# A change to a kernel

A Trainium2 kernel in raw Bass for eight cores. Each change is traced through the code before it is run; then its result is given, and at the end why.

## The inputs

From the reference program:

~~~python
D_MODEL = 2048
BATCH = 2
SEQ = 4096
DEPTH = 1
HEAD_DIM = 128
HEADS_PER_GROUP = 8
DILATED_GROUPS = ((128, 1), (512, 4), (2048, 16))
N_ATTN_GROUPS = len(DILATED_GROUPS)
ATTN_QKV = N_ATTN_GROUPS * HEADS_PER_GROUP * HEAD_DIM
ATTN_OUT = HEADS_PER_GROUP * HEAD_DIM
BLK = 128
ROPE_THETA = 500000.0
ROT_DIM = HEAD_DIM // 4
POOL_SIZES = (2, 4, 8, 16)
POOL_WIDTH = D_MODEL // 2
POOL_GROUP = POOL_WIDTH // len(POOL_SIZES)
IN_COLS = 3 * ATTN_QKV + ATTN_OUT + 2 * POOL_WIDTH + 2 * D_MODEL
NORM_EPS = 1e-6
kernel_name = "hybrid_dilated_attn_pool_gated_merge"
def setup_inputs(seed: int = 0) -> dict:
    key = jax.random.key(seed)
    ks = jax.random.split(key, 12)
    f = jnp.float32
    x = jax.random.normal(ks[0], (BATCH, SEQ, D_MODEL), f)
    norm_gain = 1.0 + 0.02 * jax.random.normal(ks[1], (D_MODEL,), f)
    w_in = jax.random.normal(ks[2], (D_MODEL, IN_COLS), f) * D_MODEL ** -0.5
    b_gates = 0.02 * jax.random.normal(ks[3], (2 * D_MODEL,), f)
    q_norm_gain = 1.0 + 0.02 * jax.random.normal(ks[4], (HEAD_DIM,), f)
    k_norm_gain = 1.0 + 0.02 * jax.random.normal(ks[5], (HEAD_DIM,), f)
    pool_maps = jax.random.normal(ks[6], (len(POOL_SIZES), POOL_GROUP, POOL_GROUP), f) * POOL_GROUP ** -0.5
    pool_scale = 1.0 + 0.1 * jax.random.normal(ks[7], (POOL_WIDTH,), f)
    w_branch_attn = jax.random.normal(ks[8], (ATTN_OUT, D_MODEL), f) * ATTN_OUT ** -0.5
    w_branch_pool = jax.random.normal(ks[9], (POOL_WIDTH, D_MODEL), f) * POOL_WIDTH ** -0.5
    w_out = jax.random.normal(ks[10], (D_MODEL, D_MODEL), f) * D_MODEL ** -0.5
    return {"x": x, "norm_gain": norm_gain, "w_in": w_in, "b_gates": b_gates,
            "q_norm_gain": q_norm_gain, "k_norm_gain": k_norm_gain,
            "pool_maps": pool_maps, "pool_scale": pool_scale,
            "w_branch_attn": w_branch_attn, "w_branch_pool": w_branch_pool, "w_out": w_out}
~~~

## The kernel

This version passes the check below. Parts that the changes do not touch are left out, as marked.

~~~python
from collections import defaultdict, namedtuple
from contextlib import ExitStack
import numpy as np
import ml_dtypes
import concourse.bass as bass
import concourse.mybir as mybir
from concourse.bass_utils import run_bass_kernel_spmd
F32 = mybir.dt.float32
BF16 = mybir.dt.bfloat16
AF = mybir.ActivationFunctionType
ALU = mybir.AluOpType
D = 2048
KC = 16
W0 = 512
SEQ = 4096
EPS = 1e-6
NHEAD = 8
SQ128 = float(np.sqrt(128.0))
BQ, BK, BV, BZA, BU, BZP, BG = 0, 24, 48, 72, 80, 88, 96
C_QG, C_KG, C_PS, C_BG, C_IC, C_GN, C_QH, C_KH = 0, 1, 2, 10, 42, 106, 122, 123
NCST = 124
# ... lines 22 to 33 left out
WROW = {k: i for i, k in enumerate(weight_rows())}
def cut(a, b, most=512):
    k = -(-(b - a) // most)
    step = -(-(b - a) // (16 * k)) * 16
# ... lines 38 to 44 stand in the diff
        self.own = own
        self.halo = []
# ... lines 47 to 50 left out
        assert r in (0, 16)
        self.nh = len(self.halo)
        self.size = [hl * (b - a) for a, b in self.halo] + [m for _, m in self.own]
# ... lines 54 to 56 left out
        self.nx = late + n
        self.nvst = NVST if hl == 128 else NVST - 1
        self.hp = -(-16 * hl // self.nx)
        self.ntab = max(self.nx + n, 2 * n + 16 * hl)
        self.stat = stat
        self.masks = _masks(self)
def _masks(kd):
# ... lines 64 to 66 left out
    full = np.concatenate([prev, cur, cur, prev], axis=1)
# ... lines 68 to 75 left out
    if kd.late:
        halo = ((k < kd.hl) & (k >= kd.hl + m - 128)).astype(np.float32)
# ... lines 78 to 89 left out
    out["mix"] = w
# ... lines 91 to 98 stand in the diff
        3: (spread(29, 33, 8), 34, spread(35, 39, 16)),
        4: (spread(46, 49, 8), 50, spread(51, 55, 16)),
# ... lines 101 to 111 left out
NOUT = max(kd.n for kd in KINDS)
XCOLS = max(kd.xcols for kd in KINDS)
NTB = max(kd.ntab for kd in KINDS)
# ... lines 115 to 120 stand in the diff
        self.limit = (nc.sbuf_usable_end - self.base) // 32 * 32
        o = 0
        self.cst, o = self.put(nc, "cst", o, [128, NCST + 4], F32)
        self.pshalf, o = self.put(nc, "pshalf", o, [128, 8], F32)
        self.halfb, o = self.put(nc, "halfb", o, [128, 32], F32)
# ... lines 126 to 132 stand in the diff
            t, o = self.put(nc, f"xs{i}", o, [128, 2 * W0], F32)
            self.xs.append(t)
    def put(self, nc, name, o, shape, dt):
        n = int(np.prod(shape[1:])) * (2 if dt == BF16 else 4)
        return nc.alloc_sbuf_tensor_at("s_" + name, shape, dt, offset=self.base + o), o + n
def layout(nc, kd, com):
# ... lines 139 to 146 stand in the diff
        return nc.alloc_sbuf_tensor_at("s_" + kd.name + name, shape, dt, offset=base + off), up(off + n)
    def many(name, k, off, shape, dt):
        ts = []
        for i in range(k):
            t, off = one(f"{name}{i}", off, shape, dt)
            ts.append(t)
        return ts, off
    o = com.end
    M.sq, o = many("sq", 2, o, [128, 512], BF16)
    M.rr, o = many("rr", 2, o, [128, 512], F32)
    HW = 16 + n_
    o_hO = o
    M.hO, o = one("hO", o, [128, KC, HW], BF16)
# ... lines 160 to 192 stand in the diff
    NV0 = M.NV0 = -(-n_ // 128) + (1 if LATE else 0)
    NV1 = M.NV1 = -(-(kd.nx // 4) // 128)
    VTW = M.VTW = max(128 * NV0, 512 * NV1, 128 * (NV2 - (16 if NH else 0)))
    K0W, K1W = 128 * NV0, 512 * NV1
    M.kw = (K0W, K1W, K2W)
    o = X
    M.NUM, o = one("NUM", o, [128, n_], F32)
    M.DEN, o = one("DEN", o, [128, n_], F32)
    M.sz, o = one("sz", o, [128, n_], F32)
    M.ez, o = many("ez", 2, o, [128, 512], F32)
    o_pT = X
    M.E, o = many("E", 4, o, [128, 512], BF16)
# ... lines 205 to 210 stand in the diff
        M.tabb, o = one("tabb", o, [128, 2, kd.ntab], BF16)
        M.rotb, o = one("rotb", o, [128, kd.nx], BF16)
        M.qS, o = many("qS", 4, o, [128, n_], BF16)
        return o
    kS, vS = [None] * 3, [None] * 3
    M.kS, M.vS = kS, vS
    def keys0(o):
        kS[0], o = many("kS0", 2, o, [128, K0W], BF16)
        return o
# ... lines 220 to 227 stand in the diff
        kS[2], o = many("k2", 2, o, [128, K2W], BF16)
        vS[2], o = many("v2", 2, o, [128, NV2, 128], BF16)
        return o
# ... lines 231 to 243 stand in the diff
    M.aT, o = one("aT", o, [128, NHEAD, n_], BF16)
# ... lines 245 to 262 stand in the diff
    M.u0, o = many("u0", 2, o_hL if LATE else M.o_vT, [128, UW], F32)
    M.ue, o = many("ue", 1, o, [128, UW], F32)
# ... lines 265 to 267 left out
    M.pm, o_tz = one("pmw", o, [128, KC * 128], BF16)
    M.pT, o = one("pT", o_pT, [128, 8, n_], BF16)
    M.mT, o = one("mT", o, [128, KC, n_], BF16)
    assert o <= o_dT
    M.dfix, _ = one("dfix", o_d, [128, 16], F32)
    M.xr, o = many("xr", 4, o_dT, [128, 512], F32)
    M.ob, o = many("ob", 3, o, [128, 512], F32)
    omax = max(m for _, m in kd.own)
# ... lines 276 to 282 stand in the diff
    out, order = [], []
# ... lines 284 to 311 left out
        for what, g, key, sp in units:
# ... lines 313 to 337 left out
def jobs_of(kd, g, M):
    n_, NH, HL = kd.n, kd.nh, kd.hl
# ... lines 340 to 344 left out
        mm = [(kb[0], qa[0], 0, n0), (kb[2], qb[0], n0, n1), (kb[1], qall, 256, n0 + n1)]
# ... lines 346 to 415 left out
    else:
        for r0 in range(0, 16, 6):
            rs = range(r0, min(16, r0 + 6))
            mm = [(lambda ks, r=r: ks[:, r:n_:16], lambda qs, r=r: qs[:, C16 * r:C16 * r + C16], C16 * (r - r0), C16)
# ... lines 420 to 428 left out
class Plan:
    def __init__(self, kd, M):
        self.kd, self.M = kd, M
        raw, self.worder = stream(kd)
# ... lines 433 to 438 stand in the diff
            if what in "KVQ":
# ... lines 440 to 462 left out
        assert [self.qk_at[s] for s in sorted(self.qk_at)] == list(range(len(self.jobs)))
# ... lines 464 to 470 left out
        for h in range(NHEAD):
            s = self.job_slot[self.unit_jobs[3 * h + 2] - 1]
            self.round_at[s + 1] = h
            for m in range(nown):
# ... lines 475 to 484 stand in the diff
            for j, s in enumerate(a):
# ... lines 486 to 494 left out
        rings = {"h": [0, 1, 2, 4, 5, 6, 7], "a": [0, 1, 2, 7], "b": [4], "n": [5, 6], "c": [4, 5, 6, 3]}
# ... lines 496 to 510 stand in the diff
                self.norm_at[len(self.norm) - 1] = o
# ... lines 512 to 518 left out
                    self.nu[j.grp] = turn("n")
            if 0 < s <= self.NP and raw[s - 1][0] == "P":
                self.zp[s - 1] = len(self.map)
                self.map[s - 1] = turn("n")
            if s in self.stat_at:
                self.stat[self.stat_at[s]] = bank(3)
        self.rope_at, self.ropes = defaultdict(list), {}
# ... lines 526 to 532 stand in the diff
                    part = s - begin[3 * h + 1] - 1
# ... lines 534 to 551 left out
        self.xval = {}
        for c in range(self.chunks):
# ... lines 554 to 560 stand in the diff
        self.last_sc = max(self.sc_at)
# ... lines 562 to 574 left out
        return k if k < self.first16 else (k - self.first16) % 8
# ... lines 576 to 582 stand in the diff
# ... lines 583 to 589 left out
        self.cst, self.msk, self.tab, self.pm = sem("cst_landed"), sem("msk_landed"), ring("tab_landed", 2), sem("pm_landed")
# ... lines 591 to 594 left out
        self.ones, self.con, self.clr, self.vz = sem("ones_set"), sem("consts_made"), sem("pads_cleared"), sem("vst_cleared")
        self.ga, self.gd = sem("gain_act"), sem("gain_dve")
        self.sqx, self.acc, self.stat = sem("x_squared"), sem("x_summed"), sem("x_sum_spread")
        self.rsl, self.rs, self.sc, self.late, self.halo = (
            sem("rms_log"), sem("rms_made"), sem("x_scaled"), sem("late_copied"), sem("pool_halo_set"))
        self.mm, self.hs, self.qk, self.pv, self.mp = (
            sem("projected"), sem("head_summed"), sem("scored"), sem("weighted"), sem("mapped"))
        self.bank = ring("bank_empty", 8)
# ... lines 603 to 606 left out
def pe_program(t, K):
    kd, M, P, s, ps = K.kd, K.M, K.P, K.s, K.ps
# ... lines 609 to 624 stand in the diff
        t.wait_ge(s.acc, 7 + 8 * c)
        if c == 0:
            t.wait_ge(s.ones, 1)
            t.matmul(ps[b][:, 0:m], lhsT=M.onesf[:], rhs=M.acc[:, 0:m], start=True, stop=False)
            t.matmul(ps[b][:, 0:m], lhsT=M.onesf[:], rhs=M.acc[:, m:2 * m], start=False, stop=True).then_inc(s.stat, 1)
        else:
            t.wait_ge(s.bank[b], use)
            t.matmul(ps[b][:, 0:m], lhsT=M.onesf[:], rhs=M.acc[:, 0:m], start=True, stop=True).then_inc(s.stat, 1)
    def head_sum(q):
# ... lines 634 to 636 left out
        if i == 0:
            t.wait_ge(s.ones, 2)
        if use:
# ... lines 640 to 646 stand in the diff
            t.matmul(ps[b][:, 0:n], lhsT=M.ones[:], rhs=sq, start=True, stop=True).then_inc(s.hs, 1)
    def scores(j):
        J = P.jobs[j]
# ... lines 650 to 659 left out
        mm = J.job["mm"]
# ... lines 661 to 664 left out
    def weighted(j):
        J = P.jobs[j]
# ... lines 667 to 688 left out
    def pool_map(q):
# ... lines 690 to 698 left out
        t.matmul(ps[b][:, 0:n], lhsT=pmv[:, 2 * gq, 128 * half:128 * half + 128], rhs=M.dT[:, 2 * gq, t0:t0 + n],
# ... lines 700 to 712 stand in the diff
# ... lines 713 to 717 left out
            wt = M.w[P.wslot(p.w)]
# ... lines 719 to 728 left out
            if p.what == "O" and p.i == 0:
                t.wait_ge(s.mT, nown * (KC - 1) + p.m + 1)
            if a < 0 and "late" not in have_x:
                have_x.add("late")
                t.wait_ge(s.late, 16 + 4 * (NH - 1))
# ... lines 734 to 740 stand in the diff
# ... lines 741 to 766 left out
        if q in P.pv_at:
# ... lines 768 to 776 stand in the diff
    NH, nown, n_ = kd.nh, len(kd.own), kd.n
    late = kd.late
    nz = ng = 0
    spilled = [0, 0]
    def square_x(c, j):
        m2 = 2 * kd.pitch[c]
# ... lines 783 to 790 stand in the diff
            if j > len(ts):
                e.wait_ge(s.acc, K.add_no(c, j - len(ts)))
            e.activation(out=ts[(j - 1) % len(ts)][:, 0:m2], in_=xv, func=AF.Square).then_inc(s.sqx, 1)
    def rms(c):
        m = kd.pitch[c]
# ... lines 796 to 804 stand in the diff
            e.wait_ge(s.rsl, 1)
        else:
            e.activation(out=rt[:, 0:m], in_=ps[b][:, 0:m], func=AF.Ln, bias=float(D * EPS)).then_inc(s.bank[b], 1)
            e.wait_ge(s.bank[b], use + 1)
        e.activation(out=rt[:, 0:m], in_=rt[:, 0:m], func=AF.Exp, scale=-0.5).then_inc(s.rs, 1)
    def square_head(q):
# ... lines 811 to 814 left out
        e.wait_ge(s.mm, q + 1)
        e.activation(out=M.sq[i % 2][:, 0:p.n], in_=ps[p.bank][:, 0:p.n], func=AF.Square).then_inc(s.sq, 1)
# ... lines 817 to 823 stand in the diff
            e.wait_ge(s.bank[ob], full)
        e.wait_ge(s.hs, i + 1)
        e.activation(out=rr[:, 0:n], in_=ps[b][:, 0:n], func=AF.Ln,
                     bias=0.0 if raw else float(128 * EPS)).then_inc(s.bank[b], 1)
# ... lines 828 to 837 left out
        dst, src = K.halo_view(p)
# ... lines 839 to 841 left out
        b, full = P.freed(q)
# ... lines 843 to 861 left out
        dst, src = K.value_view(p)
# ... lines 863 to 878 left out
    def exps(j):
        J = P.jobs[j]
# ... lines 881 to 887 left out
    def take_first(j):
        J = P.jobs[j]
# ... lines 890 to 922 left out
    def merge_gate(q):
        nonlocal ng
        p = P.pieces[q]
        if ng >= M.NTG:
            o = P.pieces[P.gat[ng - M.NTG]]
            e.wait_ge(s.mT, o.i * nown + o.m + 1)
        e.wait_ge(s.mm, q + 1)
        col = KC * p.g + p.i
# ... lines 931 to 944 stand in the diff
        if w in ("k", "K", "Q"):
# ... lines 946 to 952 stand in the diff
        elif w == "U":
# ... lines 954 to 956 left out
        elif w == "G":
# ... lines 958 to 964 stand in the diff
        for o in P.sums_at.get(q, ()):
# ... lines 966 to 972 left out
def dve_program(v, K):
    kd, M, P, s, ps = K.kd, K.M, K.P, K.s, K.ps
    NH, nown, n_ = kd.nh, len(kd.own), kd.n
    late = kd.late
    nclr = npl = nes = 0
    rope_no = 0
    def add_x(c, j):
        m2 = 2 * kd.pitch[c]
        no = K.add_no(c, j)
        ts = K.square_tiles(c)
        v.wait_ge(s.sqx, 8 * c + j + 1)
        if no > 1:
            v.wait_ge(s.acc, no - 1)
        v.tensor_tensor(out=M.acc[:, 0:m2], in0=M.acc[:, 0:m2], in1=ts[(j - 1) % len(ts)][:, 0:m2],
                        op=ALU.add).then_inc(s.acc, 1)
        if j == 7 and c:
            m = m2 // 2
            v.wait_ge(s.acc, no)
            v.tensor_tensor(out=M.acc[:, 0:m], in0=M.acc[:, 0:m], in1=M.acc[:, m:m2], op=ALU.add).then_inc(s.acc, 1)
    def scale_x(c, kc):
        m, pt = kd.size[c], kd.pitch[c]
        xv = M.xs[P.xpos(c, kc // 2)][:, pt * (kc % 2):pt * (kc % 2) + m]
        if kc == 0:
            v.wait_ge(s.rs, c + 1)
            if NH and c < NH and c >= 3:
                done = (0,) if c == 3 else (1, 2)
                v.wait_ge(s.mm, 1 + max(q for q, p in enumerate(P.pieces) if p.what in "vk" and p.m in done))
                v.wait_ge(s.late, 16 if c == 3 else 24)
            if NH and c == NH:
                v.wait_ge(s.late, 16)
                v.wait_ge(s.sc, P.scn[(2, KC - 1)])
                v.wait_ge(s.bank[P.pieces[NHEAD - 1].bank], P.pieces[NHEAD - 1].use + 1)
        if c < NH:
            dst = M.hT[c][:, kc, :]
        else:
            a = kd.own[c - NH][0]
            dst = M.hO[:, kc, 16 + a:16 + a + m]
        v.scalar_tensor_tensor(out=dst, in0=xv, scalar=M.gsc[:, kc:kc + 1], in1=K.rms_tile(c)[:, 0:m], op0=ALU.mult,
                               op1=ALU.mult).then_inc(s.sc, 1)
    def late_raw(k):
# ... lines 1013 to 1018 left out
        v.tensor_tensor(out=M.hL[:, k, r0:r1, :], in0=cutv(M.hT[0][:, k, :]), in1=cutv(M.rsb0[:, 0:kd.size[0]]),
                        op=ALU.mult).then_inc(s.late, 1)
    def late_copy(c):
        r0, r1 = kd.halo[c]
        v.wait_ge(s.sc, P.scn[(c, KC - 1)])
# ... lines 1024 to 1029 stand in the diff
        no = P.vno[q]
        if kd.hl < 128:
            v.wait_ge(s.vz, kd.nvst)
# ... lines 1033 to 1036 left out
        dst, src = K.halo_view(p)
        v.tensor_tensor(out=dst(M.vst[no % kd.nvst]), in0=src(ps[p.bank][:, 0:n]), in1=src(M.rsb0[:, 0:n]),
                        op=ALU.mult).then_inc(s.bank[p.bank], 1)
    def normed(q):
# ... lines 1041 to 1044 left out
        if p.what == "k":
# ... lines 1046 to 1048 left out
            dst, col = M.kst[no % NKST][:, 0:n], C_KH
        else:
# ... lines 1051 to 1057 left out
            if p.what == "K":
                col = C_KH if p.g == 2 else C_KG
                back = (128, 512, 0)[p.g] if late else 0
# ... lines 1061 to 1067 stand in the diff
            else:
                col = C_QH if p.g == 2 else C_QG
                r = (1, 4, 16)[p.g]
                dst = M.qS[u % 4][:, p.a:p.a + n]
                if r > 1:
                    dst = M.qS[u % 4][:].rearrange("p (r l) -> p r l", r=r)[:, :, p.a // r:(p.a + n) // r]
# ... lines 1074 to 1115 left out
    def masks(j):
        nonlocal nes
        J = P.jobs[j]
# ... lines 1119 to 1127 left out
        dst, src = J.job["sum"]
# ... lines 1129 to 1147 left out
    def take(j):
        J = P.jobs[j]
# ... lines 1150 to 1221 left out
    def merge(q):
# ... lines 1223 to 1226 left out
        b, full = P.freed(P.gat[gates[p.g]])
# ... lines 1228 to 1231 left out
        if p.g:
            for o in (q - 1, q):
                b, full = P.freed(o)
                v.wait_ge(s.bank[b], full)
            v.tensor_tensor(out=M.mT[:, p.i, a:a + n], in0=tg[0], in1=tg[1], op=ALU.add).then_inc(s.mT, 1)
    def output(q):
# ... lines 1238 to 1242 left out
        v.wait_ge(s.mm, q + 1)
        v.scalar_tensor_tensor(out=M.ob[k % 3][:, 0:p.n], in0=ps[p.bank][:, 0:p.n], scalar=0.5, in1=M.xr[k % 4][:, 0:p.n],
                               op0=ALU.mult, op1=ALU.add).then_inc(s.bank[p.bank], 1)
# ... lines 1246 to 1267 stand in the diff
        if q in P.evac_at and P.jobs[P.evac_at[q]].u % 3:
# ... lines 1269 to 1271 left out
        if q in P.fin_dve:
# ... lines 1273 to 1278 stand in the diff
        for c, kc in P.sc_at.get(q, ()):
# ... lines 1280 to 1299 left out
            output(q - 1)
# ... lines 1301 to 1306 stand in the diff
                v.wait_ge(s.ks[k], P.ks_end[k])
# ... lines 1308 to 1311 left out
        for key in P.rope_at.get(q, ()):
            rope(key)
def pool_program(g, K):
    kd, M, P, s = K.kd, K.M, K.P, K.s
    NH = kd.nh
    if NH and kd.hl < 128:
# ... lines 1318 to 1326 stand in the diff
        g.dma_start(out=M.w[sl].rearrange("p k n -> p (k n)"), in_=K.wst[WROW[key]]).then_inc(s.w[sl], 16)
        if k == P.first16 + 12:
            if NH:
                g.wait_ge(s.late, 16 + 4 * (NH - 1))
# ... lines 1331 to 1340 left out
def sp_program(e, K):
    kd, M, P, s = K.kd, K.M, K.P, K.s
    NH, nown, n_ = kd.nh, len(kd.own), kd.n
    def load_x(c, j):
# ... lines 1345 to 1357 stand in the diff
        e.dma_start(out=M.msk[:, 0:nm], in_=K.msk_d[:, 0:nm]).then_inc(s.msk, 16)
        for i, w in enumerate((kd.nx + n_, 2 * n_ + 16 * kd.hl)):
            e.dma_start(out=M.tabb[64 * i:64 * i + 64, :, 0:w], in_=K.tabb_d[64 * i:64 * i + 64, :, 0:w]).then_inc(s.tab[i], 16)
    def turn(u):
# ... lines 1362 to 1366 left out
        for q in P.tensor[("V", u)]:
            b, full = P.freed(q)
# ... lines 1369 to 1371 left out
    def halo_back(h):
        if h >= 2:
            e.wait_ge(s.pv, P.unit_jobs[3 * h - 4])
        e.dma_start(out=M.kS[2][h % 2][:, 0:16 * kd.hl], in_=K.k2d[h, :, 0:16 * kd.hl]).then_inc(s.lk[h % 2], 16)
        e.dma_start_transpose(out=M.vS[2][h % 2][:, 0:16, :], in_=K.v2d[h]).then_inc(s.lv[h % 2], 16)
# ... lines 1377 to 1384 stand in the diff
    tables()
    if NH:
        e.wait_ge(s.mm, P.ns1)
# ... lines 1388 to 1403 left out
        off = kd.xoff[NH + m] + kd.pitch[NH + m] * eb
# ... lines 1405 to 1411 left out
    last = 16 * nown
# ... lines 1413 to 1415 left out
        b, full = P.freed(P.oat[k])
# ... lines 1417 to 1422 left out
class Kernel:
    def __init__(self, nc, kd, T, ps, s, com):
        self.kd, self.ps, self.s = kd, ps, s
        M = self.M = layout(nc, kd, com)
        M.cst, M.pshalf, M.halfb, M.gsc, M.ones, M.onesf = com.cst, com.pshalf, com.halfb, com.gsc, com.ones, com.onesf
        self.P = Plan(kd, M)
        self.xc, self.wst, self.pm_d, self.msk_d, self.tabb_d, self.out_d, self.k2d, self.v2d = (
            T[k] for k in ("xc", "wst", "pm", "msk", "tabb", "out", "k2d", "v2d"))
# ... lines 1431 to 1456 stand in the diff
        w = 128 * (r1 - r0)
# ... lines 1458 to 1461 left out
    def value_view(self, p):
        kd, M = self.kd, self.M
        a, n, g = p.a, p.n, p.g
        back = (128, 512, 0)[g] if kd.late else 0
        if g == 0:
            if a >= 0:
                return (lambda t: t[:, back + a:back + a + n]), (lambda q: q)
            return (lambda t: t[:, back + a:back + a + n].rearrange("p (l r) -> p l r", r=16),
                    lambda q: q.rearrange("p (r l) -> p l r", r=16))
        r = 4 if g == 1 else (8 if kd.nh else 16)
        wd = 128 * M.NV1 if g == 1 else 128
        tv = lambda t: t[:, 0:r * wd].rearrange("p (r l) -> p r l", r=r)[:, :, (back + a) // r:(back + a + n) // r]
        if a >= 0:
            return tv, (lambda q: q.rearrange("p (l r) -> p r l", r=r))
        return (lambda t: tv(t).rearrange("p s (l q) -> p s l q", q=16 // r),
                lambda q: q.rearrange("p (q s l) -> p s l q", q=16 // r, s=r))
# ... lines 1478 to 1485 left out
def build_program():
    nc = bass.Bass("TRN2", target_bir_lowering=False)
    T = {}
# ... lines 1489 to 1494 stand in the diff
    T["tabb"] = nc.dram_tensor("tabb", [128, 2, NTB], BF16, kind="ExternalInput").ap()
    T["out"] = nc.dram_tensor("out", [16, 128, NOUT], F32, kind="ExternalOutput").ap()
    T["k2d"] = nc.dram_tensor("k2d", [NHEAD, 128, 2048], BF16, kind="Internal").ap()
    T["v2d"] = nc.dram_tensor("v2d", [NHEAD, 128, 2048], BF16, kind="Internal").ap()
    with ExitStack() as es:
        s = Sems(nc, es)
# ... lines 1501 to 1508 stand in the diff
                with eng.If(r == 1):
                    program(eng, kinds[1])
            with eng.If(r == 0):
                program(eng, kinds[0])
# ... lines 1513 to 1536 stand in the diff
    ang = (pos[None, :].astype(np.float32) * inv[:, None].astype(np.float32)).astype(np.float64)
# ... lines 1538 to 1556 left out
    for (kind, n), row in WROW.items():
# ... lines 1558 to 1571 left out
def kernel(x, norm_gain, w_in, b_gates, q_norm_gain, k_norm_gain, pool_maps, pool_scale,
# ... lines 1573 to 1579 left out
    wst = _stream(w_in, w_ba, w_bp, w_o)
    pm = np.ascontiguousarray(pmaps.reshape(4, 2, 128, 256).transpose(2, 0, 1, 3).reshape(128, KC * 128))
    bf = ml_dtypes.bfloat16
    in_maps = []
    for core in range(8):
        b, k = CORES[core]
        kd = KINDS[k]
# ... lines 1587 to 1591 left out
        nh = len(toks)
        toks += [own[a:a + m] for a, m in kd.own]
        xc = np.zeros((128, XCOLS), np.float32)
# ... lines 1595 to 1599 left out
        halo = np.concatenate(toks[0:nh]) if nh else own[0:0]
# ... lines 1601 to 1607 left out
        cst = np.zeros((128, NCST), np.float32)
# ... lines 1609 to 1615 left out
        for gq in range(4):
            kk = 2 ** (gq + 1)
# ... lines 1618 to 1624 stand in the diff
# ... lines 1625 to 1628 left out
~~~

## The check

Each version is built for the chip and then run in the instruction-level simulator with its race detector on. The run must end, and the outputs must be finite and agree with the reference within bounds. A version can fail by a data race, a semaphore race, a deadlock, NaN or inf, wrong values, a read of memory that it has not written, or a refusal by the build. The simulator fills memory that was never written with NaN and refuses most reads of bytes that still belong to an earlier tile. The race detector takes semaphore waits and drains, with what follows from them, as order. Queue order serves between TensorE's matmuls and transposes, except in the row-tile case below; on another engine it does not order a compute instruction's write after an earlier compute instruction's read, whatever the distance. It also counts as data races, when nothing orders them, two engines on one PSUM bank and 32-partition quadrant, reads included; two matmuls from different row tiles of one tiling mode into one bank and quadrant; and two Pool instructions in which different Q7 cores both read or both write the same 16 partitions, the cores being counted from each operand's start partition. A wait on an engine's compute instruction covers its earlier compute instructions. Most reads of SBUF or PSUM bytes last written under another tensor's name are refused, padding included.

## Change 1, to the kernel above

~~~diff
--- before.py
+++ after.py
@@ -38,7 +38,8 @@
     return [(c, min(step, b - c)) for c in range(a, b, step)]
 def spread(lo, hi, n):
     return [lo + i * (hi - lo) // n for i in range(n)]
-NVST, NKST = 7, 6
+NVST, NKST = 7, 5
+FIRST = 4
 class Kind:
     def __init__(self, name, n, late, hl, halo, own, stat):
         self.name, self.n, self.late, self.hl = name, n, late, hl
@@ -91,8 +92,9 @@
     return out
 KINDS = [
     Kind("a", 1200, 0, 0, [], [(0, 512), (512, 352), (864, 336)], {
-        1: (spread(3, 5, 8), 4, spread(5, 7, 16)),
-        2: (spread(8, 11, 8), 11, spread(12, 14, 16))}),
+        0: ([], 0, spread(1, 6, 16)),
+        1: (spread(4, 7, 8), 6, spread(7, 8, 16)),
+        2: (spread(9, 12, 8), 12, spread(13, 15, 16))}),
     Kind("b", 1008, 512, 75, [6, 3, 3, 4], cut(0, 1008), {
         1: (spread(11, 13, 8), 13, spread(14, 16, 16)),
         2: (spread(20, 23, 8), 24, spread(25, 29, 16)),
@@ -115,6 +117,11 @@
 NMSK = 512 * max(len(kd.masks) for kd in KINDS)
 class Bag:
     pass
+def up32(o):
+    return (o + 31) // 32 * 32
+def halo_rooms(kd):
+    sz = [up32(2 * KC * k) for k in kd.size[0:kd.nh]] + [0] * (5 - kd.nh)
+    return max(sz[0], sz[3]), max(sz[1] + sz[2], sz[4])
 class Common:
     def __init__(self, nc):
         self.base = (nc.sbuf_base + 63) // 64 * 64
@@ -126,7 +133,20 @@
         self.gsc, o = self.put(nc, "gsc", o, [128, 16], F32)
         self.ones, o = self.put(nc, "ones", o, [128, 128], BF16)
         self.onesf, o = self.put(nc, "onesf", o, [128, 128], F32)
-        self.end = (o + 31) // 32 * 32
+        self.end = up32(o)
+        halo = [kd for kd in KINDS if kd.nh]
+        self.ow = self.end + 6144 + max(up32(2 * KC * (16 + kd.n)) + up32(2 * KC * kd.late) for kd in halo)
+        self.w = []
+        for i in range(FIRST):
+            t, _ = self.put(nc, f"wf{i}", self.ow + 4096 * i, [128, KC, 128], BF16)
+            self.w.append(t)
+        o = self.ow + 16 * 4096 + NKST * 1024
+        self.o_hR = max(o + kd.nvst * (1536 if kd.hl < 128 else 1024) + halo_rooms(kd)[1] for kd in halo)
+        self.hR, o = self.put(nc, "hR", self.o_hR, [128, KC, W0], BF16)
+        self.sqf, o = self.put(nc, "sqf", o, [128, 2 * W0], F32)
+        self.acc, o = self.put(nc, "acc", o, [128, 2 * W0], F32)
+        self.o_acc_end = o
+        self.sqfx, _ = self.put(nc, "sqfx", self.o_hR - 14400, [128, 2 * W0], F32)
         o = self.top = self.limit - 8 * 8 * W0
         self.xs = []
         for i in range(8):
@@ -139,8 +159,7 @@
     n_, LATE, HL, NH = kd.n, kd.late, kd.hl, kd.nh
     base, limit = com.base, com.limit
     M = Bag()
-    def up(o):
-        return (o + 31) // 32 * 32
+    up = up32
     def one(name, off, shape, dt):
         n = int(np.prod(shape[1:])) * (2 if dt == BF16 else 4)
         assert off % 32 == 0 and off + n <= limit, (kd.name, name, off, n, limit)
@@ -160,33 +179,33 @@
     o_hL = o_hend = o
     if LATE:
         M.hL, o = one("hL", o, [128, KC, 16, LATE // 16], BF16)
-    OW = o
-    M.w = []
-    for hf in range(2 if NH else 1):
-        wt, o = one(f"w{hf}", OW + 32768 * hf, [128, 8 * KC * 128], BF16)
-        M.w += [wt[:, 2048 * i:2048 * i + 2048].rearrange("p (k n) -> p k n", n=128) for i in range(8)]
-    X = OW + 8 * 4096
+    OW = com.ow
+    M.w = list(com.w)
+    if NH:
+        t, o = many("w", 12, OW + 4096 * FIRST, [128, KC, 128], BF16)
+        X = OW + 8 * 4096
+    else:
+        t, o = many("wl", 2, o_hend, [128, KC, 128], BF16)
+        assert o <= OW
+        r, o = many("w", 2, OW + 4096 * FIRST, [128, KC, 128], BF16)
+        t, X = t + r, o
+    M.w += t
     M.xs = list(com.xs)
-    o_x = o
+    M.hR, M.acc = com.hR, com.acc
+    M.sqf = [com.sqf]
     if NH:
         M.kst, o = many("kst", NKST, o, [128, 512], BF16)
         M.vst, o = many("vst", kd.nvst, o, [128, 768 if HL < 128 else 512], BF16)
-        M.erow, o = one("erow", o, [1, W0], BF16)
-        o_hT = o
-        sz = lambda c: up(2 * KC * kd.size[c]) if c < NH else 0
-        hA, hB = max(sz(0), sz(3)), max(sz(1) + sz(2), sz(4))
-        offs = [o_hT, o_hT + hA, o_hT + hA + sz(1), o_hT, o_hT + hA]
-        M.hT = [one(f"hT{c}", offs[c], [128, KC, kd.size[c]], BF16)[0] for c in range(NH)]
-        o = o_hT + hA + hB
+        assert o + halo_rooms(kd)[1] <= com.o_hR
+        offs = [0, o, o + up(2 * KC * kd.size[1]), com.o_hR, o]
+        M.hT = [com.hR[:, :, 0:kd.size[0]]]
+        M.hT += [one(f"hT{c}", offs[c], [128, KC, kd.size[c]], BF16)[0] for c in range(1, NH)]
         x1, off = many("xt", 8, o_hO, [128, 2 * kd.size[1]], F32)
         M.xs += x1
         M.rsb0, off = one("rsb_0", off, [128, W0], F32)
+        M.erow, off = one("erow", off, [1, W0], BF16)
         assert off <= o_hend
-        o_sqf = o
-        M.sqf, o = one("sqf", o, [128, 2 * W0], F32)
-        M.sqfx, _ = one("sqfx", o_hT + hA, [128, 2 * W0], F32)
-        M.acc, o = one("acc", o, [128, 2 * W0], F32)
-        M.rsb, o = many("rsb", 2, o, [128, W0], F32)
+        M.rsb, o = many("rsb", 2, com.o_acc_end, [128, W0], F32)
         assert o <= com.top, (kd.name, o, com.top)
     K2W = 16 * HL + (1024 if NH else n_)
     NV2 = (16 if NH else 0) + (8 if NH else 16)
@@ -205,6 +224,7 @@
     M.Es, o = many("Es", 2, o, [128, 256], BF16)
     M.S16, o = one("S16", o, [128, n_], BF16)
     def early(o):
+        M.o_msk = o
         M.msk, o = one("msk", o, [128, 512 * len(kd.masks)], BF16)
         M.o_vT = o
         M.vT, o = many("vT", 2, o, [128, VTW], BF16)
@@ -220,8 +240,10 @@
     def values0(o):
         vS[0], o = many("v0", 2, o, [128, NV0, 128], BF16)
         return o
-    def group1(o):
+    def keys1(o):
         kS[1], o = many("kS1", 2, o, [128, K1W], BF16)
+        return o
+    def values1(o):
         vS[1], o = many("v1", 2, o, [128, 4 * NV1, 128], BF16)
         return o
     def group2(o):
@@ -231,13 +253,12 @@
     if NH:
         o = group2(o)
         o = o_dT = max(o, up(o_pT + 16 * n_) + 32 * n_)
-        o = values0(group1(o))
+        o = values0(values1(keys1(o)))
         o = max(o, up(o_dT + 16 * n_) + 64)
     else:
         o = early(o)
         o = o_dT = max(o, up(o_pT + 16 * n_) + 32 * n_)
-        o = values0(keys0(o))
-        o = group1(o)
+        o = values1(values0(keys1(keys0(o))))
         o_k2 = o
         o = group2(o)
     o_aT = o
@@ -245,18 +266,18 @@
     if NH:
         need = 1024 * len(kd.masks) + 4 * VTW + 4 * kd.ntab + 2 * kd.nx + 8 * n_ + 4 * K0W + 64
         o_top = (limit - need) // 32 * 32
-        assert o_top >= max(o, o_sqf), (kd.name, o_top, o, o_sqf)
+        assert o_top >= max(o, com.o_hR + 16384), (kd.name, o_top, o)
         o = keys0(early(o_top))
     o_end2 = o
     if not NH:
-        x1, off = many("xt", 5, o_k2, [128, 2 * kd.size[1]], F32)
-        assert off <= com.top
+        x1, off = many("xt", 3, X, [128, 2 * kd.size[1]], F32)
         M.xs += x1
-        M.sqf, off = one("sqf", X, [128, 2 * W0], F32)
-        M.sqfx, off = one("sqfx", off, [128, 2 * W0], F32)
-        M.acc, off = one("acc", off, [128, 2 * W0], F32)
+        t, off = one("sqfy", off, [128, 2 * W0], F32)
+        M.sqf.append(t)
+        M.rsb0, off = one("rsb_0", off, [128, W0], F32)
         M.rsb, off = many("rsb", 2, off, [128, W0], F32)
-        assert off <= M.o_vT
+        M.erow, off = one("erow", off, [1, W0], BF16)
+        assert off <= M.o_msk
     UW = M.UW = 16 + n_
     M.dT, o_d = one("dT", o_dT, [128, 8, n_], BF16)
     assert o_d + 64 <= (o_aT if NH else o_k2)
@@ -276,7 +297,6 @@
     M.NTG = 2 * len(kd.own) + 1
     M.tz, o = many("tz", 2, o_tz if NH else o_k2, [128, omax], F32)
     M.tg, o = many("tg", M.NTG, o if NH else o_end2, [128, omax], F32)
-    M.ends = (o_hT + hA + hB if NH else 0, o_end2, o_aT, M.o_vT, o_tz, o_k2 if not NH else o_top)
     return M
 Piece = namedtuple("Piece", "what i g m a n w bank use")
 def stream(kd):
@@ -433,6 +453,8 @@
         nown = len(kd.own)
         self.NP = len(raw)
         self.ns1 = sum(r[0] in "vk" for r in raw)
+        self.nfirst = self.ns1 if kd.nh else 7 * nown
+        self.raw = {s for s, r in enumerate(raw[0:self.nfirst]) if r[3] == 0}
         self.last = {}
         begin = {}
         for s, (what, i, g, m, a, n, w) in enumerate(raw):
@@ -475,10 +497,11 @@
                 self.den_at[s + 2 + m].append((h, m))
                 self.inv_at[s + 3 + m].append((h, m))
             self.fin_dve[s + 3 + nown] = h
-        self.sums_at = defaultdict(list)
+        self.sums_at, sum_of = defaultdict(list), {}
         for s, r in enumerate(raw):
             if r[0] in "kKQ":
-                self.sums_at[s + (2 if r[0] == "k" else 1)].append(s)
+                sum_of[s] = s + (2 if s < self.nfirst else 1)
+                self.sums_at[sum_of[s]].append(s)
         self.stat_at = {v[1]: c for c, v in kd.stat.items()}
         self.sq_at, self.sc_at = defaultdict(list), defaultdict(list)
         for c, (a, _, b) in kd.stat.items():
@@ -496,15 +519,14 @@
         def turn(k):
             ring[k] += 1
             return bank(rings[k][(ring[k] - 1) % len(rings[k])])
-        used = [rings["h"][i % 7] for i in range(self.ns1)]
-        if used:
-            rings["a"].sort(key=lambda b: self.ns1 - used[::-1].index(b))
+        used = [rings["h"][i % 7] for i in range(self.nfirst)]
+        rings["a"].sort(key=lambda b: self.nfirst - used[::-1].index(b))
         self.pieces, self.norm, self.norm_at, self.stat, self.qk, self.nu, self.de, self.map = [], {}, {}, {}, {}, {}, {}, {}
         self.zp = {}
         self.stat[0] = bank(3)
         for s, r in enumerate(raw + [None] * 2):
             if r is not None:
-                k = "h" if r[0] in "vk" else "c" if r[0] in "YO" else "a"
+                k = "h" if s < self.nfirst else "c" if r[0] in "YO" else "a"
                 self.pieces.append(Piece(*r, *turn(k)))
             for o in self.sums_at.get(s, ()):
                 self.norm[o] = (len(self.norm), *bank(3))
@@ -526,7 +548,7 @@
         for s in range(self.NP + 1):
             for what in "KQ":
                 for u in range(24):
-                    if self.last[(what, u)] + 1 == s:
+                    if sum_of[self.last[(what, u)]] == s:
                         self.rope_at[s].append((what, u))
             if kd.nh:
                 for h in range(NHEAD):
@@ -554,7 +576,7 @@
             for j in range(8):
                 uses[self.xpos(c, j)] += 16
                 self.xval[(c, j)] = uses[self.xpos(c, j)]
-        self.scn = {} if kd.nh else {(0, kc): kc + 1 for kc in range(KC)}
+        self.scn = {}
         for s in sorted(self.sc_at):
             for key in self.sc_at[s]:
                 self.scn[key] = len(self.scn) + 1
@@ -576,7 +598,7 @@
     def xpos(self, c, j):
         if self.kd.nh:
             return 8 + j if c in (1, 2) else j
-        return (8 * c + j) % 13
+        return (8 * c + j) % 11
     def freed(self, s):
         p = self.pieces[s]
         return p.bank, p.use + 1
@@ -609,16 +631,16 @@
     NH, nown = kd.nh, len(kd.own)
     have_w, have_x = set(), set()
     def x_ready(c, kc):
-        if (c, kc) in have_x:
-            return
-        have_x.add((c, kc))
-        if NH and c == 0:
+        if (c, kc) not in have_x:
+            have_x.add((c, kc))
+            t.wait_ge(s.sc, P.scn[(c, kc)])
+    def raw_ready(kc):
+        if ("raw", kc) not in have_x:
+            have_x.add(("raw", kc))
             if kc % 2:
                 t.wait_ge(s.gd, kc // 2 + 1)
             else:
                 t.wait_ge(s.ga, kc // 2 + 1)
-        else:
-            t.wait_ge(s.sc, P.scn[(c, kc)])
     def spread_sum(c):
         m = kd.pitch[c]
         b, use = P.stat[c]
@@ -640,7 +662,7 @@
             t.wait_ge(s.bank[b], use)
         t.wait_ge(s.sq, i + 1)
         sq = M.sq[i % 2][:, 0:n]
-        if p.what == "k" and p.m == 0:
+        if q in P.raw:
             t.matmul(ps[b][:, 0:n], lhsT=M.ones[:], rhs=sq, start=True, stop=False)
             t.matmul(ps[b][:, 0:n], lhsT=M.ones[0:1, :], rhs=M.erow[0:1, 0:n], start=False, stop=True).then_inc(s.hs, 1)
         else:
@@ -700,13 +722,10 @@
                  start=True, stop=False)
         t.matmul(ps[b][:, 0:n], lhsT=pmv[:, 2 * gq + 1, 128 * half:128 * half + 128],
                  rhs=M.dT[:, 2 * gq + 1, t0:t0 + n], start=False, stop=True).then_inc(s.mp, 1)
-    if NH:
-        t.wait_ge(s.ones, 2)
-        t.wait_ge(s.x[4], 16)
-        for _ in range(64):
-            t.matmul(ps[3][:, 0:128], lhsT=M.ones[:], rhs=M.ones[:], start=True, stop=True)
-    else:
-        spread_sum(0)
+    t.wait_ge(s.ones, 2)
+    t.wait_ge(s.x[4], 16)
+    for _ in range(64):
+        t.matmul(ps[3][:, 0:128], lhsT=M.ones[:], rhs=M.ones[:], start=True, stop=True)
     for q in range(P.NP + 1):
         p = P.pieces[q] if q < P.NP else None
         if p is not None:
@@ -734,7 +753,10 @@
             steps = 8 if p.what == "Y" else KC
             for kc in range(steps):
                 lhs = wt[:, kc, :]
-                if p.what in "vk":
+                if q in P.raw:
+                    raw_ready(kc)
+                    rhs = M.hR[:, kc, 0:n]
+                elif p.what in "vk":
                     x_ready(p.m, kc)
                     rhs = M.hT[p.m][:, kc, :]
                 elif p.what in "KVQZ":
@@ -768,9 +790,9 @@
             weighted(P.pv_at[q])
         if q - 1 in P.zp:
             pool_map(q - 1)
-        if NH and q == 0:
+        if q == 0:
             spread_sum(0)
-        if q in P.stat_at:
+        elif q in P.stat_at:
             spread_sum(P.stat_at[q])
 def act_program(e, K):
     kd, M, P, s, ps = K.kd, K.M, K.P, K.s, K.ps
@@ -783,8 +805,7 @@
         xv = M.xs[P.xpos(c, j)][:, 0:m2]
         e.wait_ge(s.x[P.xpos(c, j)], P.xval[(c, j)])
         if j == 0:
-            if c:
-                e.wait_ge(s.stat, c)
+            e.wait_ge(s.stat, c)
             e.activation(out=M.acc[:, 0:m2], in_=xv, func=AF.Square).then_inc(s.sqx, 1)
         else:
             ts = K.square_tiles(c)
@@ -796,9 +817,9 @@
         b, use = P.stat[c]
         rt = K.rms_tile(c)
         e.wait_ge(s.stat, c + 1)
-        if c > 2 or (c == 2 and not NH):
+        if c > 2:
             e.wait_ge(s.sc, P.scn[(c - 2, KC - 1)])
-        if NH and c == 0:
+        if c == 0:
             e.activation(out=rt[:, 0:m], in_=ps[b][:, 0:m], func=AF.Ln, bias=float(D * EPS)).then_inc(s.rsl, 1)
             e.activation(out=M.erow[0:1, 0:m], in_=ps[b][0:1, 0:m], func=AF.Copy, scale=float(128 * EPS),
                          bias=float(128 * EPS * D * EPS)).then_inc(s.bank[b], 1)
@@ -817,7 +838,7 @@
     def rnorm(q):
         n = P.pieces[q].n
         i, b, use = P.norm[q]
-        raw = P.pieces[q].what == "k" and P.pieces[q].m == 0
+        raw = q in P.raw
         rr = M.rr[i % 2]
         if i >= 2:
             ob, full = P.freed(P.norm_at[i - 2])
@@ -931,14 +952,6 @@
         e.activation(out=M.tg[ng % M.NTG][:, 0:p.n], in_=ps[p.bank][:, 0:p.n], func=AF.Tanh,
                      bias=M.halfb[:, col:col + 1], scale=0.5).then_inc(s.bank[p.bank], 1)
         ng += 1
-    for j in range(8):
-        if NH:
-            if j == 0:
-                e.wait_ge(s.con, 3)
-            e.wait_ge(s.x[j], 16)
-            e.activation(out=M.hT[0][:, 2 * j, :], in_=M.xs[j][:, 0:kd.size[0]], func=AF.Copy,
-                         scale=M.gsc[:, 2 * j:2 * j + 1]).then_inc(s.ga, 1)
-        square_x(0, j)
     rms(0)
     for q in range(P.NP + 1):
         w = P.pieces[q - 1].what if q else None
@@ -946,7 +959,7 @@
             square_head(q - 1)
         elif w == "v" and P.pieces[q - 1].m:
             halo_values(q - 1)
-        elif w == "V":
+        elif w == "V" and q - 1 not in P.raw:
             values(q - 1)
         elif w == "Z":
             gate(q - 1)
@@ -958,7 +971,7 @@
             merge_gate(q - 1)
         if q in P.evac_at and P.jobs[P.evac_at[q]].u % 3 == 0:
             take_first(P.evac_at[q])
-        if q - 1 in P.stat_at:
+        if q > 1 and q - 1 in P.stat_at:
             rms(P.stat_at[q - 1])
         for h, m in P.inv_at.get(q, ()):
             invert(h, m)
@@ -1024,6 +1037,15 @@
         for k in range(0, KC, 4):
             src = M.hT[c][:, k:k + 4].rearrange("p k (r l) -> p k r l", l=kd.hl)[:, :, :, kd.hl - 32:kd.hl]
             v.tensor_copy(out=M.hL[:, k:k + 4, r0:r1, :], in_=src).then_inc(s.late, 1)
+    def raw_values(q):
+        p = P.pieces[q]
+        n = p.n
+        v.wait_ge(s.clr, K.nclr0)
+        v.wait_ge(s.rs, 1)
+        v.wait_ge(s.mm, q + 1)
+        dst, src = K.value_view(p)
+        v.tensor_tensor(out=dst(M.vT[(3 * p.i + p.g) % 2]), in0=src(ps[p.bank][:, 0:n]), in1=src(M.rsb0[:, 0:n]),
+                        op=ALU.mult).then_inc(s.bank[p.bank], 1)
     def halo_values(q):
         p = P.pieces[q]
         n = p.n
@@ -1061,7 +1083,7 @@
                 o0 = 16 * kd.hl if p.g == 2 else back
                 dst = M.kS[p.g][p.i % 2][:, o0 + p.a:o0 + p.a + n]
                 if p.g and p.i < 2:
-                    v.wait_ge(s.clr, K.nclr)
+                    v.wait_ge(s.clr, K.nclr if NH or p.i else K.nclr0)
                 if p.a < 0:
                     fit = lambda ap: ap.rearrange("p (r l) -> p l r", r=16)
                     dst = dst.rearrange("p (l r) -> p l r", r=16)
@@ -1246,22 +1268,8 @@
     def clear(k):
         x, lo, hi = K.pads[k]
         v.memset(x[:, lo:hi], 0.0).then_inc(s.clr, 1)
-    v.wait_ge(s.cst, 16)
-    v.tensor_scalar_mul(out=M.gsc[:], in0=M.cst[:, C_GN:C_GN + 16], scalar1=float(np.sqrt(D))).then_inc(s.con, 1)
-    v.tensor_scalar_mul(out=M.pshalf[:], in0=M.cst[:, C_PS:C_PS + 8], scalar1=0.5).then_inc(s.con, 1)
-    v.tensor_scalar_mul(out=M.halfb[:], in0=M.cst[:, C_BG:C_BG + 32], scalar1=0.5).then_inc(s.con, 1)
-    v.wait_ge(s.con, 3)
-    for j in range(8):
-        if NH:
-            v.wait_ge(s.x[j], 16)
-            v.tensor_scalar_mul(out=M.hT[0][:, 2 * j + 1, :], in0=M.xs[j][:, W0:W0 + kd.size[0]],
-                                scalar1=M.gsc[:, 2 * j + 1:2 * j + 2]).then_inc(s.gd, 1)
-        if j:
-            add_x(0, j)
     if not NH:
-        for kc in range(KC):
-            scale_x(0, kc)
-        for k in range(len(K.pads)):
+        for k in range(K.nclr0):
             clear(k)
     for q in range(P.NP + 1):
         w = P.pieces[q - 1].what if q else None
@@ -1273,6 +1281,8 @@
             finish(P.fin_dve[q])
         if w == "v" and P.pieces[q - 1].m == 0:
             halo_values(q - 1)
+        elif w == "V" and q - 1 in P.raw:
+            raw_values(q - 1)
         for c, j in P.sq_at.get(q, ()):
             if j:
                 add_x(c, j)
@@ -1301,6 +1311,10 @@
         if NH and 1 <= q <= 8:
             late_raw(2 * q - 2)
             late_raw(2 * q - 1)
+        if not NH and q == 10:
+            v.wait_ge(s.mm, 7)
+            for k in range(K.nclr0, K.nclr):
+                clear(k)
         if NH and q == P.ns1 + 6:
             v.wait_ge(s.mm, P.ns1)
             for k in range(NKST):
@@ -1318,9 +1332,11 @@
         for k in range(kd.nvst):
             g.memset(M.vst[k][:], 0.0).then_inc(s.vz, 1)
     for k, key in enumerate(P.worder):
+        if k < FIRST:
+            continue
         sl = P.wslot(k)
-        if k < 3:
-            g.wait_ge(s.x[2 * k + 2], 16)
+        if not NH and k == 7:
+            g.wait_ge(s.x[P.xpos(1, 7)], P.xval[(1, 7)])
         if k >= P.first16 + 8 or (NH and k >= 16):
             o = k - 8 if k >= P.first16 + 8 else k - 16
             g.wait_ge(s.mm, P.wlast[o] + 1)
@@ -1345,13 +1361,14 @@
         m2 = 2 * kd.pitch[c]
         i = P.xpos(c, j)
         off = kd.xoff[c] + m2 * j
-        if NH and c == 3:
-            e.wait_ge(s.sqx, j + 1)
-            e.wait_ge(s.ga, j + 1)
-            e.wait_ge(s.gd, j + 1)
-        elif P.xval[(c, j)] > 16:
+        if P.xval[(c, j)] > 16:
             o = max((b, k) for b, k in P.xval if b < c and P.xpos(b, k) == i)
-            e.wait_ge(s.sc, P.scn[(o[0], 2 * o[1] + 1)])
+            if o[0] == 0:
+                e.wait_ge(s.sqx, o[1] + 1)
+                e.wait_ge(s.ga, o[1] + 1)
+                e.wait_ge(s.gd, o[1] + 1)
+            if (o[0], 0) in P.scn:
+                e.wait_ge(s.sc, P.scn[(o[0], 2 * o[1] + 1)])
         e.dma_start(out=M.xs[i][:, 0:m2], in_=K.xc[:, off:off + m2]).then_inc(s.x[i], 16)
     def tables():
         nm = 512 * len(kd.masks)
@@ -1377,8 +1394,8 @@
     for c in range(1, P.chunks):
         if c == 1:
             e.wait_ge(s.w[7 if NH else 3], 16)
-        if c == 2:
-            e.wait_ge(s.w[15 if NH else 7], 16)
+        if c == 2 and NH:
+            e.wait_ge(s.w[15], 16)
         for j in range(8):
             load_x(c, j)
     e.wait_ge(s.sc, len(P.scn))
@@ -1431,26 +1448,24 @@
         self.mask_at = {k: 512 * i for i, k in enumerate(kd.masks)}
         K0W, K1W, K2W = M.kw
         pads = [(x, 0, M.VTW) for x in M.vT] + [(x, (128 if kd.late else 0) + kd.n, K0W) for x in M.kS[0]]
+        early = 0 if kd.nh else 1
+        pads += [(x, kd.nx, K1W) for x in M.kS[1][0:early]]
         self.pads = [x for x in pads if x[1] < x[2]]
         self.nclr0 = len(self.pads)
-        pads = [(x, kd.nx, K1W) for x in M.kS[1]]
+        pads = [(x, kd.nx, K1W) for x in M.kS[1][early:]]
         if kd.nh:
             pads += [(x, 16 * kd.hl + kd.n, K2W) for x in M.kS[2]]
         self.pads += [x for x in pads if x[1] < x[2]]
         self.nclr = len(self.pads)
     def square_tiles(self, c):
         M = self.M
-        if c == 0 or not self.kd.nh:
-            return [M.sqf, M.sqfx]
         if 2 * self.kd.size[c] <= W0:
-            return [M.sqf[:, 0:W0], M.sqf[:, W0:2 * W0]]
-        return [M.sqf]
+            return [M.sqf[0][:, 0:W0], M.sqf[0][:, W0:2 * W0]]
+        return M.sqf
     def add_no(self, c, j):
         return j if c == 0 else 7 + 8 * (c - 1) + j
     def rms_tile(self, c):
-        if self.kd.nh:
-            return self.M.rsb[(c - 1) % 2] if c else self.M.rsb0
-        return self.M.rsb[c % 2]
+        return self.M.rsb[(c - 1) % 2] if c else self.M.rsb0
     def halo_view(self, p):
         hl = self.kd.hl
         r0, r1 = self.kd.halo[p.m]
@@ -1489,6 +1504,7 @@
     T["kind"] = nc.dram_tensor("kind", [1, 1], mybir.dt.int32, kind="ExternalInput").ap()
     T["xc"] = nc.dram_tensor("xc", [128, XCOLS], F32, kind="ExternalInput").ap()
     T["wst"] = nc.dram_tensor("wst", [len(WROW), 128, KC * 128], F32, kind="ExternalInput").ap()
+    T["wf"] = nc.dram_tensor("wf", [FIRST, 128, KC * 128], F32, kind="ExternalInput").ap()
     T["pm"] = nc.dram_tensor("pm", [128, KC * 128], F32, kind="ExternalInput").ap()
     T["cst"] = nc.dram_tensor("cst", [128, NCST], F32, kind="ExternalInput").ap()
     T["msk"] = nc.dram_tensor("msk", [128, NMSK], BF16, kind="ExternalInput").ap()
@@ -1501,8 +1517,7 @@
         ps = [es.enter_context(nc.psum_tensor(f"ps{i}", [128, 512], F32)) for i in range(8)]
         com = Common(nc)
         kinds = [Kernel(nc, kd, T, ps, s, com) for kd in KINDS]
-        def choose(eng, program):
-            r = eng.value_load(T["kind"][0:1, 0:1])
+        def choose(eng, program, r):
             with eng.If(r != 0):
                 with eng.If(r == 2):
                     program(eng, kinds[2])
@@ -1513,24 +1528,55 @@
         with nc.Block() as block:
             @block.tensor
             def _(t):
-                choose(t, pe_program)
+                choose(t, pe_program, t.value_load(T["kind"][0:1, 0:1]))
             @block.scalar
             def _(e):
                 e.dma_start(out=com.cst[:, 0:NCST], in_=T["cst"]).then_inc(s.cst, 16)
-                choose(e, act_program)
+                r = e.value_load(T["kind"][0:1, 0:1])
+                e.wait_ge(s.con, 3)
+                for j in range(8):
+                    e.wait_ge(s.x[j], 16)
+                    e.activation(out=com.hR[:, 2 * j, :], in_=com.xs[j][:, 0:W0], func=AF.Copy,
+                                 scale=com.gsc[:, 2 * j:2 * j + 1]).then_inc(s.ga, 1)
+                    dst = com.acc if j == 0 else (com.sqfx, com.sqf)[j % 2]
+                    if j > 2:
+                        e.wait_ge(s.acc, j - 2)
+                    e.activation(out=dst[:], in_=com.xs[j][:], func=AF.Square).then_inc(s.sqx, 1)
+                choose(e, act_program, r)
             @block.vector
             def _(v):
                 v.memset(com.onesf[:], 1.0).then_inc(s.ones, 1)
                 v.memset(com.ones[:], 1.0).then_inc(s.ones, 1)
-                choose(v, dve_program)
+                r = v.value_load(T["kind"][0:1, 0:1])
+                v.wait_ge(s.cst, 16)
+                v.tensor_scalar_mul(out=com.gsc[:], in0=com.cst[:, C_GN:C_GN + 16], scalar1=float(np.sqrt(D))).then_inc(s.con, 1)
+                v.tensor_scalar_mul(out=com.pshalf[:], in0=com.cst[:, C_PS:C_PS + 8], scalar1=0.5).then_inc(s.con, 1)
+                v.tensor_scalar_mul(out=com.halfb[:], in0=com.cst[:, C_BG:C_BG + 32], scalar1=0.5).then_inc(s.con, 1)
+                v.wait_ge(s.con, 3)
+                for j in range(8):
+                    v.wait_ge(s.x[j], 16)
+                    v.tensor_scalar_mul(out=com.hR[:, 2 * j + 1, :], in0=com.xs[j][:, W0:2 * W0],
+                                        scalar1=com.gsc[:, 2 * j + 1:2 * j + 2]).then_inc(s.gd, 1)
+                    if j:
+                        v.wait_ge(s.sqx, j + 1)
+                        if j > 1:
+                            v.wait_ge(s.acc, j - 1)
+                        v.tensor_tensor(out=com.acc[:], in0=com.acc[:], in1=(com.sqfx, com.sqf)[j % 2][:],
+                                        op=ALU.add).then_inc(s.acc, 1)
+                choose(v, dve_program, r)
             @block.gpsimd
             def _(g):
-                choose(g, pool_program)
+                r = g.value_load(T["kind"][0:1, 0:1])
+                for k in range(FIRST):
+                    if k < 3:
+                        g.wait_ge(s.x[2 * k + 2], 16)
+                    g.dma_start(out=com.w[k][:].rearrange("p k n -> p (k n)"), in_=T["wf"][k]).then_inc(s.w[k], 16)
+                choose(g, pool_program, r)
             @block.sync
             def _(e):
                 for j in range(8):
                     e.dma_start(out=com.xs[j][:], in_=T["xc"][:, 2 * W0 * j:2 * W0 * j + 2 * W0]).then_inc(s.x[j], 16)
-                choose(e, sp_program)
+                choose(e, sp_program, e.value_load(T["kind"][0:1, 0:1]))
     return nc
 def _table(pos):
     inv = 500000.0 ** (-np.arange(0, 32, 2, dtype=np.float64) / 32.0)
@@ -1618,7 +1664,8 @@
             ic[gq] = 1.0 / np.minimum(np.arange(16) + 1, kk) if start == 0 else 1.0 / kk
         cst[:, C_IC:C_IC + 64] = ic.reshape(1, 64)
         cst[:, C_GN:C_GN + 16] = f(norm_gain).reshape(16, 128).T
-        in_maps.append({"kind": np.full((1, 1), k, np.int32), "xc": xc, "wst": wst, "pm": pm, "cst": cst,
+        wf = np.ascontiguousarray(wst[[WROW[key] for key in stream(kd)[1][0:FIRST]]])
+        in_maps.append({"kind": np.full((1, 1), k, np.int32), "xc": xc, "wst": wst, "wf": wf, "pm": pm, "cst": cst,
                         "msk": msk.astype(bf), "tabb": tabb.astype(bf)})
     res = run_bass_kernel_spmd(nc, in_maps, core_ids=list(range(8)))
     out = np.zeros((2, SEQ, D), np.float32)
~~~

### Trace

1. Hunks in order.
 - Constants: NKST 6→5, FIRST=4. Kind "a" gains a stat entry 0, `([], 0, spread(1, 6, 16))`, and new slots for chunks 1 and 2.
 - `halo_rooms` and `Common`: shared wf0..3, hR, sqf, acc and sqfx at fixed offsets.
 - `layout`: `M.w` is built from shared tiles; hT[0] is a view of hR; erow moves; "a" gets wl, xt×3, sqfy, rsb_0; kS1 and v1 are split.
 - Plan: `nfirst`, `raw`, `sum_of`, bank ring choice, empty `scn`, xpos modulo 11.
 - PE: `raw_ready`, warm-up for every kind, `spread_sum(0)` after piece 0.
 - ACT and DVE: the chunk-0 loops move to the shared prologue; `raw_values`; late clear of pads at q == 10.
 - Pool: first four weights come from the new `wf`. SP: new waits in `load_x`.
 - Kernel: pads, `square_tiles`, `rms_tile`. Host: `wf`.

2. Space in the halo kinds. `end` = 512+32+128+64+256+512 = 1504. Kind b gives 32·1024 + 32·512 = 49152, so if b is the larger, ow = 1504+6144+49152 = 56800. NKST costs one KiB less and erow leaves this stretch. Kind c's sizes are in lines left out, so `assert o <= com.top` cannot be totalled here. Kind a's wl tiles end at 1504+6144+38912+8192 = 54752, below ow, so `assert o <= OW` holds.

3. Prologue squares: can ACT overwrite a tile still being added? j=1 goes to sqf, j=2 to sqfx, and j=3 to sqf again after `e.wait_ge(s.acc, j - 2)`, that is acc ≥ 1, which is the add of j=1. At j=7 the wait is acc ≥ 5, the add of j=5, which read sqf. DVE waits sqx ≥ j+1 and acc ≥ j-1 before each add. The accumulator starts as the j=0 square, covered by sqx ≥ 2. These accesses are ordered.

4. Prologue hR: even kc comes from ACT with `ga`, odd kc from DVE with `gd`. `raw_ready` waits kc // 2 + 1 on the matching semaphore: kc=0 needs ga 1, kc=15 needs gd 8. Each inc belongs to the instruction that writes that slice. The gains are guarded on both engines by `wait_ge(s.con, 3)`. The operands are SBUF tensors with a [P,1] scalar, which both engines can take.

5. Input slots of kind a, `(8 * c + j) % 11`: chunk 0 takes 0..7, chunk 1 takes 8,9,10,0..4, chunk 2 takes 5..10,0,1. Slots 8..10 are xt tiles of 2·352 fp32, enough for pitches 352 and 336 if pitch equals size. Chunk 1, j=3 reuses slot 0: SP waits sqx 1, ga 1, gd 1, and, since (0,0) is in scn, also the scale of kc=1. Every chunk-0 reader is named.

6. Pool for kind a at k=7: waits for x[4] to reach xval of (1,7), 32. That load waits on scaling chunk 0, kc=9, which `spread(1, 6, 16)` places at 1 + 45//16 = 3. Pieces 0..6 use weights 0..6, so this wait has no cycle by itself.

7. Stat banks, by hand for kind a. `self.stat_at = {v[1]: c for c, v in kd.stat.items()}` now gives {0: 0, 6: 1, 12: 2}. In Plan, `self.stat[0] = bank(3)` still stands before the loop. The loop `for s, r in enumerate(raw + [None] * 2)` starts at s=0 and ends its body with `if s in self.stat_at: self.stat[self.stat_at[s]] = bank(3)`. At s=0 this allots bank 3 a second time for chunk 0. Is one allotment unused? Before the change kind a had keys 1 and 2 only, so only one was made. The body of `bank` is left out; its results are used as `b, use`, with `freed` returning use + 1, so each call takes the next use: chunk 0 holds use 1, and use 0 belongs to nobody.

8. Who increments `bank[3]` for those two uses? PE: `if q == 0: spread_sum(0)` followed by `elif`, so one spread, and its c == 0 branch does not wait on the bank. ACT: `rms(0)` once before the loop; in the loop `if q > 1 and q - 1 in P.stat_at` skips q=1. The c == 0 branch increments `rsl` with the Ln and `s.bank[b]` once with the erow Copy. The 64 warm-up matmuls carry no increment. After chunk 0, bank[3] therefore stands at 1, while the plan has counted 2.

9. The next user of bank 3. `self.norm[o] = (len(self.norm), *bank(3))` for the first K or Q piece, at slot s+2 because s < nfirst, gives use 2 if it precedes slot 6; the chunk-1 stat at slot 6 is the other candidate. In `head_sum`: `if use:` then `t.wait_ge(s.bank[b], use)`, bank[3] ≥ 2. `spread_sum(1)` has the same `t.wait_ge(s.bank[b], use)`. The only later increments of bank[3] come from evacuations of results PE has not yet produced: `rnorm` waits `hs`, `rms(1)` waits `stat`. PE waits for 2 and the value stays 1.

10. Could something else raise it? Ring "c" uses bank 3 only for Y and O pieces, after this point in the same PE queue. Rings "h", "a", "b" and "n" omit 3. Halo kinds are not touched: kind b's printed keys start at 1, so stat[0] is allotted once there, and the first norm there has use 1, matched by the erow Copy.

11. Remaining places, briefly. `raw_values` waits clr, rs, mm before reading PSUM and rsb0, and increments the bank once; ACT skips raw V, so there is no double increment. The q == 10 clear waits mm ≥ 7, after all raw readers of hR. Whether kind a's other pads overlap sqfx depends on the mask count, which is left out.

12. Weighing: the prologue and input reuse are ordered as traced. The fault is the doubled bank-3 allotment for chunk 0 in kind a: TensorE waits for a second `bank_empty` 3 increment that only work behind that wait can give. It is met on every schedule, early on the kind-a cores; possible overlaps in unprinted sizes rank below it. The forecast is a hang.

Verdict before the run: it deadlocks (chance of passing: 7 in 100).

### Result

The version deadlocked.

~~~text
DeadlockException: Deadlock detected!
simulate(): machine quiescent with 5 timeline(s) still parked — deadlock:
  Core 0: ACT waits for PE, PE waits for ACT.
  The program has branches, so an instruction said to be still to come may never run.
  Core 0: ACT is stuck at I-34931 (EventSemaphore, just before kernel.py:847): s_head_summed (Sem181) is 0 and must be >= 1. PE I-19310 (Matmult, kernel.py:667) would add 1, but comes 3 instructions after I-19307, where PE is stuck; 143 more instructions would add to it.
  Core 0: PE is stuck at I-19307 (EventSemaphore, just before kernel.py:666): s_bank_empty3 (Sem188) is 1 and must be >= 2. ACT I-34932 (Activation, kernel.py:847) would add 1, but comes 1 instruction after I-34931, where ACT is stuck; 181 more instructions would add to it.
  Core 0: PL is stuck at I-46571 (EventSemaphore, just before kernel.py:1343): s_x_landed4 (Sem104) is 16 and must be >= 32. SP I-47681 (DMACopy, kernel.py:1372) would add 16, but comes 6 instructions after I-47675, where SP is stuck.
  Core 0: SP is stuck at I-47675 (EventSemaphore, just before kernel.py:1372): s_x_scaled (Sem177) is 7 and must be >= 8. DVE I-43090 (TensorScalarPtr, kernel.py:1023) would add 1, but comes 2 instructions after I-43088, where DVE is stuck; 40 more instructions would add to it.
  Core 0: DVE is stuck at I-43088 (EventSemaphore, just before kernel.py:1098): s_rnorm_made (Sem194) is 0 and must be >= 1. ACT I-34934 (Activation, kernel.py:850) would add 1, but comes 3 instructions after I-34931, where ACT is stuck; 143 more instructions would add to it.
~~~

## Trying a fix

Steps 7 to 9 found it: the new entry 0 of kind a allots bank 3 twice. PE I-19307, in head_sum, needs s_bank_empty3 ≥ 2; it holds 1. ACT I-34931 awaits that sum. Slot 0 must skip its allotment; the initial one already serves every kind.

~~~diff
--- before.py
+++ after.py
@@ -543,5 +543,5 @@
                 self.zp[s - 1] = len(self.map)
                 self.map[s - 1] = turn("n")
-            if s in self.stat_at:
+            if s and s in self.stat_at:
                 self.stat[self.stat_at[s]] = bank(3)
         self.rope_at, self.ropes = defaultdict(list), {}
~~~

Chunk 0 now takes only use 0 of bank 3, so the first head sum waits for 1, the count that the erow Copy supplies. The entry still schedules the scaling of chunk 0, and halo kinds plan as before. No space changes. The main risk is a fault that the early stop hid, such as an overlap of kind a's pads or tables with the shared prologue tiles, or bank order in the longer first phase. Chance of passing: 66 in 100.

The patched version passed the check.

The run bears out the cause: with slot 0 skipping its allotment, the same check ends and passes. The patch cures the fault and gives up nothing of the change; chunk 0's scaling slots and all the waits stay, and the waits on bank 3 in kind a ask for a count one lower. The printed engine loops already pass over slot 0, so no other place needs mending. The run does not prove each hunk of the change by itself, and the patched version was not run on a chip.

## Why change 1 failed

A wait is met only by increments that execute, so each use of a bank that Plan counts towards a later wait must have one increment that an engine program issues and that does not depend on that wait. The rule comes from the code and the message. In the kernel before the change, `stat_at` of kind "a" had slots 4 and 11 only, for chunks 1 and 2, so the same lines allotted the bank to chunk 0 once. A chip would hang as well: the Trainium skill's page on debugging hangs lists unsatisfiable semaphore waits as a cause.

The trace in hindsight. Steps 7 to 9 decided it, and they hold. Step 9 left open whether the head sum or chunk 1's spread would be met first; the message settles the head sum. Step 6's scaling slots fit the stop: kc 0 to 6 fall in slots 1 and 2, so `s_x_scaled` is 7. Steps 2, 6, 10 and 11 rest partly on left-out lines (kind c's sizes and stat entries, the order in `stream`, the mask count). The patched version settles the open assert and the pad doubt for the check.

To carry over. When a table gains an entry for an item that older code already allots separately, recount the planned uses of each bank against the increments the engine programs really issue.
